# A change to a kernel

A Trainium2 kernel in raw Bass. Each change is traced through the code before it is run; then its result is given, and at the end why.

## The inputs

From the reference program:

~~~python
D_MODEL = 1024
BATCH = 1
SEQ = 256
DEPTH = 1
GRID_W = 64
N_Q_HEADS = 16
N_KV_HEADS = 4
HEAD_DIM = 64
ROPE_THETA = 10000.0
Q_BLOCK = 128
SSD_EXPAND = 2
D_INNER = SSD_EXPAND * D_MODEL
SSD_HEAD_DIM = 64
N_SSD_HEADS = D_INNER // SSD_HEAD_DIM
N_SSD_GROUPS = 4
D_STATE = 128
D_CONV = 5
CHUNK = 128
D_FF = 4 * D_MODEL
EPS = 1e-6
ATTN_Q_DIM = N_Q_HEADS * HEAD_DIM
ATTN_KV_DIM = N_KV_HEADS * HEAD_DIM
CONV_DIM = D_INNER + 2 * N_SSD_GROUPS * D_STATE
D_IN_PROJ = ATTN_Q_DIM + 2 * ATTN_KV_DIM + CONV_DIM + D_INNER + 2 * N_SSD_HEADS + 2 * D_MODEL
CHUNK_2 = 64
QBLK = 128
MIX_WIDTH = D_MODEL
DIFF_QK_DIM = 64
DIFF_V_DIM = 2 * DIFF_QK_DIM
DIFF_HEADS = (MIX_WIDTH // 2) // DIFF_V_DIM
SB_DIM = 64
SB_HEADS = (MIX_WIDTH // 2) // SB_DIM
NUM_BUCKETS = 32
MAX_DISTANCE = 128
D_FF_2 = ((8 * D_MODEL + 3 * 256 - 1) // (3 * 256)) * 256
DIFF_Q_COLS = DIFF_HEADS * 2 * DIFF_QK_DIM
DIFF_V_COLS = DIFF_HEADS * DIFF_V_DIM
SB_COLS = SB_HEADS * SB_DIM
def setup_inputs(seed=0):
    out = dict(first_inputs(seed))
    for name, value in second_inputs(seed + 1).items():
        if name != "x":
            out[name + "_2"] = value
    return out
def setup_inputs(seed=0):
    import zlib
    import numpy as np
    out = dict(_drawn_inputs(seed))
    spreads = {}
    factors = {'norm1_w': 8.0,
     'norm2_w': 5.201,
     'q_norm_w': 8.0,
     'k_norm_w': 8.0,
     'conv_b': 22.338,
     'ssd_D': 200.0,
     'ssd_norm_w': 25.11,
     'q_norm_w_2': 3.34,
     'k_norm_w_2': 3.428,
     'lambda_q1_2': 8.0,
     'lambda_k1_2': 6.873,
     'lambda_q2_2': 200.0,
     'diff_out_norm_w_2': 24.036,
     'lambda_k2_2': 64.0,
     'sb_out_norm_w_2': 26.501,
     'norm2_w_2': 8.0}
    for name, (base, spread) in spreads.items():
        noise = np.random.default_rng([zlib.crc32(name.encode()), seed]).standard_normal(out[name].shape)
        drawn = base * np.exp(spread * noise) if base else spread * noise
        out[name] = __import__('jax').numpy.asarray(drawn.astype(out[name].dtype))
    for name, factor in factors.items():
        out[name] = (out[name] * factor).astype(out[name].dtype)
    return out
~~~

## The kernel

This version passes the check below. Parts that the changes do not touch are left out, as marked.

~~~python
import concourse.bass as bass
from concourse import mybir
from contextlib import ExitStack
import numpy as np
T = 256
P = 128
NT = T // P
D = 1024
KD = D // P
NQ, NKV, HD = 16, 4, 64
DI = 2048
ND = DI // P
NH, NG = 32, 4
HG = NH // NG
CONV = 5
NC_ = (DI + 2 * NG * P) // P
# ... lines 17 to 25 left out
PHASES = (("dt", 1), ("q", 4), ("k", 1), ("v", 1), ("xbc", 12), ("z", 8), ("ga", 4), ("ao", 4),
          ("gs", 4), ("so", 8), ("wo", 4), ("m1", 16), ("m2", 16), ("in2", 12), ("out2", 4),
# ... lines 28 to 57 left out
        ("cos", T), ("sin", T), ("half", 2))
TABS2 = (("sbmask", 3 * P), ("bucket", 512), ("flip", P))
def spans(parts):
    at, out = 0, {}
    for n, k in parts:
        out[n] = (at, at + k)
        at += k
    return out, at
CSPAN, NCOL = spans(COLS)
TSPAN, NTAB = spans(TABS)
T2SPAN, NTAB2 = spans(TABS2)
def transformer_pair(nc, w_dram, x_dram, cols_dram, tabs_dram, tabs2_dram, out_dram):
    f32, f32r = mybir.dt.float32, mybir.dt.float32r
    ACT = mybir.ActivationFunctionType
    ALU = mybir.AluOpType
    AX = mybir.AxisListType
    KB = 1024
    here = [1152]
    def place(name, shape, dt, at=None):
        size = -(-4 * int(np.prod(shape[1:])) // 32) * 32
        if at is None:
            at = here[0]
            here[0] += size
        return nc.alloc_sbuf_tensor_at(name, shape, dt, offset=at)
    raw = place("raw", [P, RING, CW], f32)
    whi = place("whi", [P, RING, CW], f32r)
    wlo = place("wlo", [P, RING, CW], f32r)
    csil = place("csil", [P, KD], f32)
    mod = place("mod", [P, 48], f32)
    mscale = place("mscale", [P, 2 * KD], f32)
    root = place("root", [P, NT], f32)
# ... lines 89 to 96 stand in the diff
    cols = place("cols", [P, NCOL], f32)
    tabs0 = here[0]
    tabs = place("tabs", [P, NTAB], f32)
    dtk = place("dtk", [P, NT, 2 * NH], f32)
# ... lines 101 to 110 stand in the diff
    eb = place("eb", [P, 2 * 512], f32, A0 - 4 * KB)
    ind = place("ind", [P, 2 * NH], f32r, rq0)
    dsel = place("dsel", [P, 2 * HG], f32, rq0 + 4 * 2 * NH)
    csr = place("csr", [P, NT, P], f32r, tabs0 + 4 * TSPAN["gt"][0])
    qt = place("qt", [P, KD, T], f32, A0)
    athi = place("athi", [P, KD, T], f32r, A0)
    atlo = place("atlo", [P, KD, T], f32r, A0 + 8 * KB)
    kvt = place("kvt", [P, 4, T], f32, A0 + 16 * KB)
    vtok = place("vtok", [P, NT, T], f32, A0 + 20 * KB)
    xcv = place("xcv", [P, NC_, T], f32, A0 + 22 * KB)
    sslo = place("sslo", [P, ND, T], f32r, A0 + 22 * KB)
    zt = place("zt", [P, ND, T], f32, A0 + 46 * KB)
    sshi = place("sshi", [P, ND, T], f32r, A0 + 46 * KB)
    xtok = place("xtok", [P, NT, DI], f32, A0 + 62 * KB)
    mghi = place("mghi", [P, KD, T], f32r, A0 + 62 * KB)
    mglo = place("mglo", [P, KD, T], f32r, A0 + 70 * KB)
    btok = place("btok", [P, NT, NG * P], f32, A0 + 78 * KB)
    gsd = place("gsd", [P, KD, T], f32, A0)
    tat = place("tat", [P, KD, T], f32, A0 + 82 * KB)
    TMP = A0 + 90 * KB
    h32 = place("h32", [P, KD, T], f32, A0 + 46 * KB)
    sqx = place("sqx", [P, KD, T], f32, A0 + 54 * KB)
    h0 = place("h0", [P, KD, T], f32, A0 + 54 * KB)
    dtt = place("dtt", [P, NT, 2 * NH], f32, A0 + 62 * KB)
    dte = place("dte", [P, NT, 2 * NH], f32, A0 + 63 * KB)
    dtf = place("dtf", [P, T], f32, A0 + 64 * KB)
# ... lines 137 to 163 left out
    sqn = place("sqn", [P, KD, T], f32, A0 + 82 * KB)
# ... lines 165 to 196 left out
    ctx = ExitStack()
    with ctx:
        banks = [ctx.enter_context(nc.psum_tensor(f"bank{i}", [P, 512], f32)) for i in range(8)]
        gemm_bank, side = banks[:2], banks[2:]
        def use(r):
            return r // RING + 1
        def turned(value, turn, per=TURN):
            return value if turn is None else turn * per + value
        def at_block(buffer, first, n, turn, per):
            if turn is None:
                return buffer[:, first:first + n, :].rearrange("p a t -> p (a t)")
            return buffer[:, bass.ds(turn * per + first, n), :].rearrange("p a t -> p (a t)")
        def sem(name):
            return ctx.enter_context(nc.semaphore(name))
        raw_in = [sem(f"raw_in{i}") for i in range(RING)]
        hi_done = sem("hi_done")
        raw_used = [sem(f"raw_used{i}") for i in range(RING)]
        gemm_done = sem("gemm_done")
        c_in, cols_in, ident_in, tabs_in, tabs2_in, x_in = (
            sem("c_in"), sem("cols_in"), sem("ident_in"), sem("tabs_in"), sem("tabs2_in"), sem("x_in"))
        act_step, dve_step, pool_step = sem("act_step"), sem("dve_step"), sem("pool_step")
        x_new = sem("x_new")
        sq_done = sem("sq_done")
        ss_done = sem("ss_done")
        root_done = sem("root_done")
# ... lines 222 to 227 stand in the diff
        csil_done, modp_done, mod_done = sem("csil_done"), sem("modp_done"), sem("mod_done")
        dtf_done, dtt_done = sem("dtf_done"), sem("dtt_done")
        dtb_done, dtl_done, dta_done, dsum_done, dexp_done, dec_done = (
            sem("dtb_done"), sem("dtl_done"), sem("dta_done"), sem("dsum_done"), sem("dexp_done"),
            sem("dec_done"))
        qkv_out, qsq_done, qss_done, qroot_done, rq_done = (
            sem("qkv_out"), sem("qsq_done"), sem("qss_done"), sem("qroot_done"), sem("rq_done"))
        rqx_done, qbc_done, qn_done, swap_done, qcos_done, qsin_done, qrot_done = (
            sem("rqx_done"), sem("qbc_done"), sem("qn_done"), sem("swap_done"), sem("qcos_done"),
            sem("qsin_done"), sem("qrot_done"))
        vt_done, vtok_done = sem("vt_done"), sem("vtok_done")
        tap0_done, conv_done, silu_done = sem("tap0_done"), sem("conv_done"), sem("silu_done")
        xt_done, xtok_done = sem("xt_done"), sem("xtok_done")
        sc_done, max_done, exp_done, norm_done, pt_done, ptc_done, pv_done, ath_done, atl_done = (
            sem("sc_done"), sem("max_done"), sem("exp_done"), sem("norm_done"), sem("pt_done"),
            sem("ptc_done"), sem("pv_done"), sem("ath_done"), sem("atl_done"))
        z_out, zs_done = sem("z_out"), sem("zs_done")
        cst_done, csr_done, sel_done, bd_done = (
            sem("cst_done"), sem("csr_done"), sem("sel_done"), sem("bd_done"))
        grp_done = sem("grp_done")
        cb_done, cbm_done, segf_done, segb_done, bc_done, sf_out, late_done, eb_done, ebc_done, w_done = (
            sem("cb_done"), sem("cbm_done"), sem("segf_done"), sem("segb_done"), sem("bc_done"),
            sem("sf_out"), sem("late_done"), sem("eb_done"), sem("ebc_done"), sem("w_done"))
        xd_done, st_done, stc_done, yo_done, yd_done, yz_done, ysq_done, sqs_done = (
# ... lines 252 to 295 left out
        uses("m2", 8, x_new, 1, KD)
# ... lines 297 to 334 left out
        def _(pool):
# ... lines 336 to 342 left out
            def rotated(n):
                pool.wait_ge(qsin_done, n + 1)
                pool.wait_ge(qcos_done, n + 1)
                nc.gpsimd.tensor_tensor(out=rope_block(n), in0=rot1[:, n % 2, :], in1=rot2[:, n % 2, :],
                                        op=ALU.add).then_inc(qrot_done, 1)
# ... lines 348 to 352 left out
            def group_halves(i):
                if i >= 2:
                    pool.wait_ge(bc_done, i - 1)
                one = gsel[:, i % NG:i % NG + 1]
                nc.gpsimd.tensor_copy(grp[:, i % 2, HD:2 * HD], bass.AP(
                    tensor=one.tensor, offset=one.offset, ap=[list(one.ap[0]), [0, HD]])).then_inc(grp_done, 1)
            def decayed(i):
                g, t = i % NG, i // NG
# ... lines 361 to 366 left out
            def squares(i):
                g, t = i % NG, i // NG
                pool.wait_ge(ysq_done, i + 1)
                dst = sqs[:, t * P:(t + 1) * P]
                for j in range(4):
# ... lines 372 to 374 left out
                    else:
# ... lines 376 to 379 left out
                        ins = nc.gpsimd.tensor_tensor(out=dst, in0=dst, in1=src, op=ALU.add)
# ... lines 381 to 405 left out
            for i in range(8):
                group_halves(i)
                if i == NG:
                    pool.wait_ge(segf_done, NG)
                    own_rows(1, 0)
                    pool.wait_ge(segb_done, NG)
# ... lines 412 to 421 left out
        def _(act):
# ... lines 423 to 442 left out
            def squares_of(n, b):
                if n > 0:
                    act.wait_ge(x_new, KD * (n - 1) + b + 1)
                dst = sqx if n == 0 else sqn
                nc.scalar.activation(dst[:, b, :], xres[:, b, :], ACT.Square).then_inc(sq_done, 1)
            def root_of(n):
                act.wait_ge(ss_done, n + 1)
                nc.scalar.activation(root[:, :], side[4][:, 0:NT], ACT.Sqrt, bias=epsc[:, 0:1],
                                     scale=1.0 / D).then_inc(root_done, 1)
            def first_parts(n):
                buf = h32 if n == 0 else hn
                for b in range(KD):
                    act.wait_ge(hx_done, KD * n + b + 1)
                    if n == 0:
                        ins = nc.scalar.activation(hhi[:, b, :], buf[:, b, :], ACT.Identity,
                                                   bias=mod[:, b:b + 1], scale=mscale[:, b:b + 1])
                    elif n == 1:
                        ins = nc.scalar.activation(hhi[:, b, :], buf[:, b, :], ACT.Identity,
                                                   bias=mod[:, 24 * n + b:24 * n + b + 1])
# ... lines 462 to 511 left out
            for i in range(13):
                c = FIRST["xbc"] + i
                if i == 1:
                    act.wait_ge(rq_done, 1)
                    nc.scalar.activation(rqx[:, :, :, :], spread(rq[:, :, :], 3, HD), ACT.Copy)\
# ... lines 517 to 611 left out
            def iteration_parts(i):
                g, t = i % NG, i // NG
# ... lines 614 to 618 left out
            def iteration_weights(i):
                g, t = i % NG, i // NG
# ... lines 621 to 661 left out
            nc.scalar.activation(root[:, :], side[4][:, 0:NT], ACT.Sqrt, bias=epsc[:, 0:1],
# ... lines 663 to 691 left out
            for i in range(16):
                split(FIRST["m2"] + i + AHEAD)
# ... lines 694 to 748 left out
            for i in range(12):
# ... lines 750 to 761 left out
                if i == 4:
# ... lines 763 to 771 left out
                    nc.scalar.activation(rqx2[:, :, :, :], spread(rq[:, :, 0:16], 3, HD), ACT.Copy)\
# ... lines 773 to 850 left out
        def _(dve):
# ... lines 852 to 866 left out
            def modulation(i):
# ... lines 868 to 876 left out
                for k in range(4):
                    kb = 4 * half + k
                    w = raw[:, r % RING, k * 512:(k + 1) * 512]
                    if k > 0:
                        after()
                    if kb == 0:
                        ins = nc.vector.tensor_scalar(a, w, csil[:, kb:kb + 1], None, ALU.mult)
                    else:
                        ins = nc.vector.scalar_tensor_tensor(out=a, in0=w, scalar=csil[:, kb:kb + 1],
                                                             in1=a, op0=ALU.mult, op1=ALU.add)
                    if k < 3:
                        step(ins)
                    else:
                        ins.then_inc(raw_used[r % RING], 1)
            def modulation_out(first, n, sums):
                dve.wait_ge(modp_done, sums)
                part = slice(first, first + n)
                nc.vector.tensor_tensor(out=mod[:, part], in0=side[5][:, part], in1=col("bada", first, n),
                                        op=ALU.add).then_inc(mod_done, 1)
            def scales(n):
                at = 8 + 24 * n
                dve.wait_ge(mod_done, 1 + 3 * n)
                nc.vector.scalar_tensor_tensor(out=mscale[:, KD * n:KD * n + KD],
                                               in0=mod[:, at:at + KD], scalar=1.0,
                                               in1=col("n1w" if n == 0 else "n2w", 0, KD),
                                               op0=ALU.add, op1=ALU.mult).then_inc(mod_done, 1)
            def inverse_root(n):
                dve.wait_ge(root_done, n + 1)
# ... lines 905 to 910 stand in the diff
                for b in range(KD + 1):
                    if b < KD:
                        if n < 2:
                            w = mscale[:, KD * n + b:KD * n + b + 1]
                        else:
                            w = col("n1w2" if n == 2 else "n2w2", b)
                        if b == 0 and n < 2:
                            dve.wait_ge(mod_done, 2 + 3 * n)
                        nc.vector.scalar_tensor_tensor(out=buf[:, b, :], in0=xres[:, b, :], scalar=w,
                                                       in1=side[4][:, 0:T], op0=ALU.mult, op1=ALU.mult)\
                          .then_inc(hx_done, 1)
                    if b > 0:
                        a = b - 1
                        dve.wait_ge(h_done, KD * n + a + 1)
                        if n < 2:
                            ins = nc.vector.scalar_tensor_tensor(
                                out=hlo[:, a, :], in0=buf[:, a, :], scalar=mod[:, 24 * n + a:24 * n + a + 1],
                                in1=hhi[:, a, :].bitcast(f32), op0=ALU.add, op1=ALU.subtract)
                        else:
                            ins = nc.vector.tensor_tensor(out=hlo[:, a, :], in0=buf[:, a, :],
                                                          in1=hhi[:, a, :].bitcast(f32), op=ALU.subtract)
                        ins.then_inc(hlo_done, 1)
            step(nc.vector.memset(epsc[:, :], EPS))
            step(nc.vector.memset(onec[:, :], 1.0))
            dve.wait_ge(csil_done, 1)
# ... lines 936 to 943 left out
            step(nc.vector.tensor_scalar(qw8[:, 0:1], col("qw"), HD ** -0.5, None, ALU.mult))
# ... lines 945 to 949 left out
            for b in range(KD + 1):
                if b < KD:
                    dve.wait_ge(hx_done, b + 1)
                    scaled.append(step(nc.vector.tensor_scalar(
                        h0[:, b, :], h32[:, b, :], mscale[:, b:b + 1], mod[:, b:b + 1], ALU.mult, ALU.add)))
# ... lines 955 to 961 left out
            for i in range(6):
                split(FIRST["q"] + i + AHEAD)
                if i == 1:
                    modulation(ADA_FIRST)
                    dve.wait_ge(dtt_done, 1)
                    nc.vector.tensor_tensor(out=dtt[:, :, :], in0=side[4][:, 0:4 * NH].rearrange(
                        "p (t h) -> p t h", t=NT), in1=spread(col("dtb", 0, 2 * NH), 1, NT), op=ALU.add)\
                      .then_inc(dtb_done, 1)
                if i == 3:
                    dve.wait_ge(dtl_done, 1)
                    step(nc.vector.scalar_tensor_tensor(out=dtk[:, :, :], in0=dtt[:, :, :], scalar=0.0,
                                                        in1=dte[:, :, :], op0=ALU.max, op1=ALU.add))
# ... lines 974 to 980 left out
            def block_norm(n):
                dve.wait_ge(qbc_done, n + 1)
                head_norm(n, rope_block(n), col("kw") if n < 2 else qw8[:, 0:1], side[1 + n % 2])
# ... lines 984 to 989 left out
            for i in range(12):
# ... lines 991 to 999 left out
                for k, tap in enumerate((0, 1, 3, 4)):
                    s = tap - CONV // 2
                    lo, hi = max(0, -s), min(T, T - s)
                    for m in range(2):
# ... lines 1004 to 1009 left out
                        ins = nc.vector.scalar_tensor_tensor(
                            out=o, in0=u[:, m * T + lo + s:m * T + hi + s],
                            scalar=col("convw", CONV * f + tap), in1=o, op0=ALU.mult, op1=ALU.add)
# ... lines 1013 to 1016 left out
                if i == 0:
                    dve.wait_ge(qroot_done, 1)
                    nc.vector.reciprocal(rq[:, :, :], rqs[:, :, :]).then_inc(rq_done, 1)
# ... lines 1020 to 1030 left out
                if i == 2:
                    dve.wait_ge(ident_in, 16)
                    dve.wait_ge(rqx_done, 1)
                    nc.vector.tensor_tensor(out=ind[:, :], in0=tab("ident")[:, 0:2 * NH],
                                            in1=tab("ident")[:, 2 * NH:4 * NH], op=ALU.add).then_inc(sel_done, 1)
                    dve.wait_ge(sel_done, 1)
                    nc.vector.tensor_reduce(dsel[:, :].rearrange("p (d h) -> p d h", d=2),
                                            ind[:, :].bitcast(f32).rearrange("p (d g h) -> p d h g", d=2, g=NG),
                                            AX.X, ALU.add).then_inc(sel_done, 1)
                    nc.vector.tensor_reduce(gsel[:, :], ind[:, :].bitcast(f32).rearrange(
                        "p (d g h) -> p g d h", d=2, g=NG), AX.XY, ALU.add, negate=True).then_inc(sel_done, 1)
                    dve.wait_ge(sel_done, 3)
                    nc.vector.tensor_copy(ngsel[:, :], gsel[:, :]).then_inc(sel_done, 1)
# ... lines 1044 to 1099 left out
            def decayed_products(i):
                g, t = i % NG, i // NG
                dve.wait_ge(cbm_done, 2 * i + 2)
                for h in range(HG):
                    dve.wait_ge(kf_done, HG * i + h + 1)
                    step(nc.vector.scalar_tensor_tensor(
                        out=kw_[:, h, :], in0=cbb[:, :],
                        scalar=dtk[:, t, NH + g * HG + h:NH + g * HG + h + 1], in1=kw_[:, h, :],
                        op0=ALU.mult, op1=ALU.add))
# ... lines 1109 to 1112 left out
            def outputs(i):
                g, t = i % NG, i // NG
# ... lines 1115 to 1121 left out
                nc.vector.tensor_tensor(out=y, in0=side[5][:, :], in1=y, op=ALU.add).then_inc(ydr_done, 1)
                dve.wait_ge(ydr_done, i + 1)
                for j in range(4):
                    step(nc.vector.scalar_tensor_tensor(
                        out=y4[:, j, :], in0=xcv[:, 4 * g + j, t * P:(t + 1) * P],
                        scalar=col("ssdd", 4 * g + j), in1=y4[:, j, :], op0=ALU.mult, op1=ALU.add))
# ... lines 1128 to 1139 left out
            def outputs_second(i):
                g, t = i % NG, i // NG
# ... lines 1142 to 1177 left out
            nc.vector.reciprocal(rcol[:, :], root[:, :]).then_inc(srcol_done, 1)
# ... lines 1179 to 1184 left out
            for i in range(8):
                dve.wait_ge(gemm_done, FIRST["so"] + i + 1)
                if i >= 2:
                    dve.wait_ge(mgl_done, i - 1)
                nc.vector.tensor_tensor(out=so32[:, i % 2, :], in0=gemm_bank[(USE["so"] + i) % 2][:, 0:T],
                                        in1=gsd[:, i, :], op=ALU.mult).then_inc(so_out, 1)
                dve.wait_ge(so_out, i + 1)
                nc.vector.tensor_tensor(out=mg32[:, i % 2, :], in0=so32[:, i % 2, :], in1=tat[:, i, :],
                                        op=ALU.add).then_inc(mg_done, 1)
                if i < 7:
                    split(FIRST["so"] + i + 1 + AHEAD)
                dve.wait_ge(mgh_done, i + 1)
                nc.vector.tensor_tensor(out=mglo[:, i, :], in0=mg32[:, i % 2, :],
                                        in1=mghi[:, i, :].bitcast(f32), op=ALU.subtract)\
                  .then_inc(mgl_done, 1)
                if i in (2, 5):
                    modulation(19 if i == 2 else 20)
            def add_block(u, half, b, gate):
                p = gemm_bank[u % 2][:, half * T:(half + 1) * T]
                if gate is None:
                    ins = nc.vector.tensor_tensor(out=xres[:, b, :], in0=p, in1=xres[:, b, :], op=ALU.add)
                else:
                    ins = nc.vector.scalar_tensor_tensor(out=xres[:, b, :], in0=p, scalar=gate,
                                                         in1=xres[:, b, :], op0=ALU.mult, op1=ALU.add)
                ins.then_inc(x_new, 1)
# ... lines 1210 to 1215 stand in the diff
                    add_block(USE["wo"] + i, m, b, mod[:, 16 + b:17 + b])
                if i == 0:
                    modulation(21)
                if i == 1:
                    modulation_out(36, 4, 10)
                    scales(1)
            inverse_root(1)
            dve.wait_ge(sq_done, 2 * KD)
            dve.wait_ge(mgl_done, 8)
            normed(1)
            def squared_chunk(i, turn=None):
                split(FIRST["m1"] + i + AHEAD, turn)
                dve.wait_ge(fr_done, turned(i + 1, turn))
                nc.vector.tensor_tensor(out=ff[:, i % 2, :], in0=fr[:, i % 2, :], in1=fr[:, i % 2, :],
                                        op=ALU.mult).then_inc(ff_done, 1)
                dve.wait_ge(ff_done, turned(i + 1, turn))
                dve.wait_ge(fhi_done, turned(i + 1, turn))
                nc.vector.tensor_tensor(out=at_block(flo, 2 * i, 2, turn, 2 * TURN), in0=ff[:, i % 2, :],
                                        in1=at_block(fhi, 2 * i, 2, turn, 2 * TURN).bitcast(f32),
                                        op=ALU.subtract).then_inc(flo_done, 1)
            for i in range(PEELED):
                squared_chunk(i)
                if i < 2:
                    modulation(22 + i)
            with dve.Fori(0, (SIZE["m1"] - PEELED) // TURN) as turn:
                for i in range(PEELED, PEELED + TURN):
                    squared_chunk(i, turn)
            modulation_out(40, 8, 12)
            dve.wait_ge(mod_done, 6)
            for i in range(16):
# ... lines 1246 to 1251 stand in the diff
            normed(2)
            for k in range(2):
                step(nc.vector.tensor_tensor(out=sp2[:, 0, k * HD:(k + 1) * HD],
                                             in0=col("lq1" if k == 0 else "lq2", 0, HD),
                                             in1=col("lk1" if k == 0 else "lk2", 0, HD), op=ALU.mult))
            after()
            nc.vector.tensor_reduce(sm2[:, 0:2], sp2[:, 0, 0:2 * HD].rearrange("p (k d) -> p k d", k=2),
                                    AX.X, ALU.add).then_inc(lam_done, 1)
            step(nc.vector.tensor_scalar(qw8[:, 1:2], col("qw2"), HD ** -0.5, None, ALU.mult))
            step(nc.vector.tensor_scalar(sm2[:, 80:81], col("dow"), 1.0 - LAMBDA_INIT, None, ALU.mult))
            def map_logits(n):
                h, s = n // 2, n % 4
                dve.wait_ge(ds_done, n + 1)
                if h >= 2:
                    dve.wait_ge(datt_done, h - 1)
                step(nc.vector.tensor_tensor(out=lg[:, s, :], in0=scores_bank("map", n)[:, 0:3 * P],
                                             in1=bias2[:, h, :], op=ALU.add))
                after()
                step(nc.vector.tensor_reduce(sm2[:, 48 + 2 * s:49 + 2 * s], lg[:, s, 0:P], AX.X, ALU.max,
                                             negate=True))
                nc.vector.tensor_reduce(sm2[:, 49 + 2 * s:50 + 2 * s], lg[:, s, P:3 * P], AX.X, ALU.max,
                                        negate=True).then_inc(dmax_done, 1)
            def map_difference(h):
                s = 2 * h % 4
# ... lines 1276 to 1295 left out
            def stick_masked(h):
                dve.wait_ge(sz_done, h + 1)
                nc.vector.scalar_tensor_tensor(out=zm[:, h, :], in0=scores_bank("stick", h)[:, 0:3 * P],
                                               scalar=HD ** -0.5, in1=tab2("sbmask"), op0=ALU.mult,
                                               op1=ALU.add).then_inc(zm_done, 1)
            def softplus(k):
                dve.wait_ge(ln_done, k + 1)
                part = sp2[:, 4 * k:4 * k + 4, :].rearrange("p h t -> p (h t)")
                nc.vector.scalar_tensor_tensor(out=part, in0=zm[:, 4 * k:4 * k + 4, :].rearrange(
                    "p h t -> p (h t)"), scalar=0.0, in1=part, op0=ALU.max, op1=ALU.add).then_inc(sp_done, 1)
# ... lines 1306 to 1310 left out
            def out_sums(n):
# ... lines 1312 to 1316 left out
                nc.vector.tensor_reduce(dst, ysq2[:, n % 2, :].rearrange("p (h d) -> p h d", h=k), AX.X,
                                        ALU.add).then_inc(y2ss_done, 1)
# ... lines 1319 to 1342 left out
            def query_key_norms(h):
                dve.wait_ge(qbc_done, 10 + h + 1)
                for k, (n, w) in enumerate(((h, qw8[:, 1:2]), (4 + h, col("kw2")))):
                    head_norm(n, p2[:, n, :], w, brief_bank("spread", h)[:, k * T:(k + 1) * T])
            def map_part(i):
                for j in range(2):
# ... lines 1349 to 1352 left out
                    nc.vector.tensor_tensor(out=part, in0=gemm_bank[(USE["out2"] + 2 * i + j) % 2][:, :],
                                            in1=part, op=ALU.add).then_inc(xpart_done, 1)
            dve.wait_ge(tabs2_in, 16)
            for i in range(12):
# ... lines 1357 to 1361 left out
                if i == 6:
# ... lines 1363 to 1368 left out
                    step(nc.vector.tensor_scalar(sm2[:, 5:6], sm2[:, 4:5], LAMBDA_INIT, None, ALU.add))
# ... lines 1370 to 1392 left out
                if i == 4:
                    dve.wait_ge(qroot_done, 2)
                    nc.vector.reciprocal(rq[:, :, 0:16], rqs[:, :, 0:16]).then_inc(rq_done, 1)
# ... lines 1396 to 1401 left out
                    map_logits(1)
                if i == 9:
                    map_difference(2)
                    stick_masked(0)
                    stick_masked(1)
                if i == 10:
                    stick_masked(4)
                    stick_masked(5)
                if i == 11:
                    stick_logits(0)
                    stick_logits(1)
            mixed_second(0)
            mixed_second(1)
            map_part(0)
            stick_logits(2)
            softplus(1)
            for h in range(3, SH2):
                stick_logits(h)
            split(FIRST["out2"] + AHEAD)
            out_sums(2)
            out_sums(3)
            out_normed(1)
            map_part(1)
            mixed_second(2)
# ... lines 1426 to 1432 stand in the diff
                        add_block(USE["out2"] + 2 * i + j, m, 4 * i - 8 + 2 * j + m, None)
                    if j == 0:
                        split(FIRST["out2"] + i + AHEAD)
            inverse_root(3)
            normed(3)
            def gated_chunk(i, turn=None):
                split(FIRST["gu"] + i + AHEAD, turn)
                dve.wait_ge(fr_done, turned(16 + i + 1, turn))
                if i >= 2:
                    dve.wait_ge(fhi_done, turned(16 + i - 1, turn))
                nc.vector.tensor_tensor(out=ff[:, i % 2, 0:T], in0=gemm_bank[(USE["gu"] + i) % 2][:, T:2 * T],
                                        in1=fr[:, i % 2, 0:T], op=ALU.mult).then_inc(ff_done, 1)
                dve.wait_ge(fhi_done, turned(16 + i + 1, turn))
                nc.vector.tensor_tensor(out=at_block(flo, i, 1, turn, TURN), in0=ff[:, i % 2, 0:T],
                                        in1=at_block(fhi, i, 1, turn, TURN).bitcast(f32), op=ALU.subtract)\
                  .then_inc(flo_done, 1)
            for i in range(PEELED):
                gated_chunk(i)
            with dve.Fori(0, (SIZE["gu"] - PEELED) // TURN) as turn:
                for i in range(PEELED, PEELED + TURN):
                    gated_chunk(i, turn)
            done = 0
            for i in range(SIZE["dn"]):
                split(FIRST["dn"] + i + AHEAD)
                while done < KD and (22 * (done + 1) - 1) // CB <= i:
                    dve.wait_ge(gemm_done, FIRST["dn"] + i + 1)
                    nc.vector.tensor_tensor(out=oute[:, done, :], in0=gemm_bank[(USE["dn"] + done) % 2][:, 0:T],
                                            in1=xres[:, done, :], op=ALU.add).then_inc(res_done, 1)
                    done += 1
        @block.tensor
        def _(pe):
# ... lines 1464 to 1474 left out
                mm(out, whi[:, c % RING, w], hi[:, kb, :], start, False)
                mm(out, whi[:, c % RING, w], lo[:, kb, :], False, False)
                return mm(out, wlo[:, c % RING, w], hi[:, kb, :], False, stop)
            def half(name, i, m, hi, lo, turn=None):
                c, u = FIRST[name] + i, USE[name] + i
                if m == 0:
                    arrived(c, turn)
                    bank_free(u, turn)
                for kb in range(KD):
                    last = product(c, m * KD + kb, gemm_bank[u % 2][:, m * T:(m + 1) * T], hi, lo, kb,
                                   kb == 0, kb == KD - 1)
                if m == 1:
                    last.then_inc(gemm_done, 1)
            def pairs(name, i, hi, lo, turn=None):
                half(name, i, 0, hi, lo, turn)
                half(name, i, 1, hi, lo, turn)
            def first_pair(name, hi, lo, made, before):
                c, u = FIRST[name], USE[name]
                arrived(c)
                bank_free(u)
                for kb in range(KD):
                    pe.wait_ge(made, before + kb + 1)
                    for m in range(2):
                        last = product(c, m * KD + kb, gemm_bank[u % 2][:, m * T:(m + 1) * T], hi, lo, kb,
# ... lines 1499 to 1510 stand in the diff
                    repeated = bass.AP(tensor=one.tensor, offset=one.offset, ap=[list(one.ap[0]), [0, P]])
                    last = mm(side[4][:, t * P:(t + 1) * P], repeated, tab("ident"))
                last.then_inc(s, 1)
            def modulation(u):
                r = AT["ada", 2 * u + 1]
                pe.wait_ge(raw_used[r % RING], use(r))
                for j in range(4):
                    last = mm(side[5][:, 4 * u + j:4 * u + j + 1], acc[:, u % 2, j * P:(j + 1) * P],
                              onec[:, :])
                last.then_inc(modp_done, 1)
# ... lines 1521 to 1526 stand in the diff
            pe.wait_ge(rcol_done, 1)
            spread_roots(rcol, rb_done)
            modulation(2)
            modulation(3)
            arrived(0)
            o = gemm_bank[0][0:2 * NH, 0:T]
            for kb in range(KD):
                pe.wait_ge(hlo_done, kb + 1)
                w = slice(kb * 2 * NH, (kb + 1) * 2 * NH)
                mm(o, whi[:, 0, w], hhi[:, kb, :], kb == 0, False)
                mm(o, whi[:, 0, w], hlo[:, kb, :], False, False)
                last = mm(o, wlo[:, 0, w], hhi[:, kb, :], False, kb == KD - 1)
            last.then_inc(gemm_done, 1)
            for i in range(6):
                pairs(("q", "q", "q", "q", "k", "v")[i], i if i < 4 else 0, hhi, hlo)
                if i == 0:
                    pe.wait_ge(dtf_done, 1)
                    for t in range(NT):
                        last = nc.tensor.transpose(side[4][:, 2 * NH * t:2 * NH * (t + 1)],
                                                   dtf[0:2 * NH, t * P:(t + 1) * P],
                                                   tab("ident", 2 * NH)[:, 0:2 * NH])
                    last.then_inc(dtt_done, 1)
                if i == 4:
                    pe.wait_ge(dta_done, 1)
# ... lines 1551 to 1668 left out
            def products(i):
                g, t = i % NG, i // NG
# ... lines 1671 to 1673 left out
                mm(side[2][:, 0:P], xcv[:, ND + g, tok], xcv[:, ND + NG + g, tok]).then_inc(cb_done, 1)
# ... lines 1675 to 1686 left out
            def decays(i, d):
                g, t = i % NG, i // NG
# ... lines 1689 to 1698 left out
            def states(i):
                g, t = i % NG, i // NG
# ... lines 1701 to 1703 left out
            def outputs_off(i):
                g, t = i % NG, i // NG
# ... lines 1706 to 1709 left out
                for j in range(4):
                    last = mm(side[3][:, j * P:(j + 1) * P], st[:, j * P:(j + 1) * P],
                              xcv[:, ND + NG + g, tok])
                last.then_inc(yo_done, 1)
            def outputs_own(i):
                g, t = i % NG, i // NG
# ... lines 1716 to 1725 left out
            for k in range(12):
# ... lines 1727 to 1741 left out
                if k == 11:
                    pe.wait_ge(sqs_done, 8)
                    for t in range(NT):
                        last = mm(side[4][:, t:t + 1], sqs[:, t * P:(t + 1) * P], onec[:, :])
# ... lines 1746 to 1749 left out
                if 1 <= k <= 8:
                    states(k - 1)
                    decays(k - 1, 1)
                if 2 <= k <= 9:
                    outputs_own(k - 2)
            pe.wait_ge(sslo_done, 8)
            for i in range(8):
                c, u = FIRST["so"] + i, USE["so"] + i
                arrived(c)
                bank_free(u)
                for kb in range(ND):
                    last = product(c, kb, gemm_bank[u % 2][:, 0:T], sshi, sslo, kb, kb == 0, kb == ND - 1)
                last.then_inc(gemm_done, 1)
                if i == 0:
                    pe.wait_ge(srcol_done, 1)
                    spread_roots(rcol, srb_done)
            for i in range(4):
                if i == 0:
                    first_pair("wo", mghi, mglo, mgl_done, 0)
                else:
                    pairs("wo", i, mghi, mglo)
                if i == 2:
                    pe.wait_ge(mod_done, 4)
                    modulation(10)
# ... lines 1774 to 1784 stand in the diff
                if i == 0:
                    first_pair("m1", hhi, hlo, hlo_done, KD)
                else:
                    pairs("m1", i, hhi, hlo)
                if i == 3:
                    modulation(11)
            with pe.Fori(0, (SIZE["m1"] - PEELED) // TURN) as turn:
                for i in range(PEELED, PEELED + TURN):
                    pairs("m1", i, hhi, hlo, turn)
            def long_sums(name, nkb, made, per):
                for i in range(SIZE[name]):
                    c = FIRST[name] + i
                    arrived(c)
                    for b in range(CB):
                        m, kb = (i * CB + b) // nkb, (i * CB + b) % nkb
                        u = USE[name] + m
                        if kb == 0:
                            bank_free(u)
                        if m == 0 and kb % per == 0:
# ... lines 1804 to 1813 stand in the diff
                j = order.index((kind, n))
                if j >= 2:
                    kind, n = order[j - 2]
                    s, at, per = read[kind]
                    pe.wait_ge(s, at + per * (n + 1))
            def scores_free(kind, n):
                pool_free(SCORES, SCORES_READ, kind, n)
            def brief_free(kind, n):
                pool_free(BRIEF, BRIEF_READ, kind, n)
            def stick_scores(h):
                rows = slice((h % 2) * HD, (h % 2 + 1) * HD)
                q, k = p2[rows, 12 + h // 2, :], p2[rows, 16 + h // 2, :]
                scores_free("stick", h)
                pe.wait_ge(in2_out, 9 + h // 4)
                o = scores_bank("stick", h)
                mm(o[:, 0:T], k[:, 0:P], q)
                mm(o[:, T:3 * P], k[:, P:T], q[:, P:T]).then_inc(sz_done, 1)
            def stick_sums(h):
                brief_free("sums", h)
                pe.wait_ge(sp_done, h // 4 + 1)
                o = brief_bank("sums", h)
                mm(o[:, 0:T], tab("ge"), sp2[:, h, 0:T], True, False)
                mm(o[:, P:T], tab("ones"), sp2[:, h, T:3 * P], False, True)
                mm(o[:, T:3 * P], tab("ge"), sp2[:, h, T:3 * P]).then_inc(cs_done, 1)
            def stick_outputs(h):
# ... lines 1839 to 1944 left out
                    map_scores(6)
                    map_scores(7)
                    map_outputs(0)
                if i == 9:
                    map_weights(2)
                    map_outputs(1)
                    stick_scores(2)
                    stick_scores(3)
                if i == 10:
                    map_outputs(2)
                    map_outputs(3)
                    stick_scores(6)
                    stick_scores(7)
            def half_sums(i, hi, lo, first):
                c = FIRST["out2"] + i
                arrived(c)
                for b in range(CB):
                    m, kb = b // 4, b % 4
                    u = USE["out2"] + 2 * i + m // 2
                    if b in (0, 2):
                        pe.wait_ge(mxl_done, first // 2 + b // 2 + 1)
                    if b % 8 == 0:
                        bank_free(u)
                    last = product(c, b, gemm_bank[u % 2][:, (m % 2) * T:(m % 2 + 1) * T], hi, lo, first + kb,
# ... lines 1969 to 1977 stand in the diff
            mixed_feature_major(0)
            mixed_feature_major(1)
            values_token_major(2)
            values_token_major(3)
            half_sums(0, mdhi, mdlo, 0)
            for h in range(2, SH2):
                stick_sums(h)
            pe.wait_ge(ar_done, SH2)
            for h in range(SH2):
                stick_outputs(h)
            half_sums(1, mdhi, mdlo, 0)
            mixed_feature_major(2)
# ... lines 1990 to 1997 stand in the diff
                if i == 0:
                    first_pair("gu", hhi, hlo, hlo_done, 3 * KD)
                else:
                    pairs("gu", i, hhi, hlo)
            with pe.Fori(0, (SIZE["gu"] - PEELED) // TURN) as turn:
                for i in range(PEELED, PEELED + TURN):
                    pairs("gu", i, hhi, hlo, turn)
            long_sums("dn", FF2 // P, 16, 1)
def constants():
    i = np.arange(P)
    out, out2 = np.zeros((P, NTAB), np.float32), np.zeros((P, NTAB2), np.float32)
    def put(name, a):
        into, (s, e) = (out, TSPAN[name]) if name in TSPAN else (out2, T2SPAN[name])
        into[:a.shape[0], s:e] = a
    put("ident", np.eye(P))
    put("le", i[:, None] <= i[None, :])
    put("ge", i[:, None] >= i[None, :])
    put("gt", i[:, None] > i[None, :])
    put("lt", i[:, None] < i[None, :])
    put("ones", np.ones((P, P)))
    put("half", i[:, None] // HD == np.arange(2)[None, :])
    swap = np.zeros((P, P))
    for m in range(P):
        if m % 32 < 16:
# ... lines 2022 to 2047 left out
def kernel(**inputs):
# ... lines 2049 to 2056 left out
    sizes = np.cumsum([NQ * HD, NKV * HD, NKV * HD, DI + 2 * NG * P, DI, 2 * NH, 2 * D])
# ... lines 2058 to 2107 left out
~~~

## The check

Each version is built for the chip and then run in the instruction-level simulator with its race detector on. The run must end, and the outputs must be finite and agree with the reference within bounds. A version can fail by a data race, a semaphore race, a deadlock, NaN or inf, wrong values, a read of memory that it has not written, or a refusal by the build. The simulator fills memory that was never written with NaN and refuses most reads of bytes that still belong to an earlier tile. The race detector takes semaphore waits and drains, with what follows from them, as order. Queue order serves between TensorE's matmuls and transposes, except in the row-tile case below; on another engine it does not order a compute instruction's write after an earlier compute instruction's read, whatever the distance. It also counts as data races, when nothing orders them, two engines on one PSUM bank and 32-partition quadrant, reads included; two matmuls from different row tiles of one tiling mode into one bank and quadrant; and two Pool instructions in which different Q7 cores both read or both write the same 16 partitions, the cores being counted from each operand's start partition. A wait on an engine's compute instruction covers its earlier compute instructions. Most reads of SBUF or PSUM bytes last written under another tensor's name are refused, padding included.

## Change 1, to the kernel above

~~~diff
--- before.py
+++ after.py
@@ -89,8 +89,8 @@
     rcol = place("rcol", [P, NT], f32)
     qw8 = place("qw8", [P, 2], f32)
     epsc = place("epsc", [P, 1], f32)
-    onec = place("onec", [P, 1], f32)
-    gsel = place("gsel", [P, NG], f32)
+    rq0 = here[0]
+    rq = place("rq", [P, NT, 20], f32)
     hhi = place("hhi", [P, KD, T], f32r)
     hlo = place("hlo", [P, KD, T], f32r)
     xres = place("xres", [P, KD, T], f32)
@@ -101,10 +101,10 @@
     dta = place("dta", [P, NT, 2 * NH], f32)
     aneg = place("aneg", [P, 2 * NH], f32)
     dec = place("dec", [P, NT, NH], f32)
-    rq0 = here[0]
-    rq = place("rq", [P, NT, 20], f32)
+    onec = place("onec", [P, 1], f32)
     rqs = place("rqs", [P, NT, 20], f32)
     grp = place("grp", [P, 2, 3 * HD], f32r)
+    gsel = place("gsel", [P, NG], f32)
     ngsel = place("ngsel", [P, NG], f32r)
     acc = place("acc", [P, 2, 512], f32)
     A0 = here[0]
@@ -222,6 +222,7 @@
         rcol_done = sem("rcol_done")
         rb_done = sem("rb_done")
         rbc_done = sem("rbc_done")
+        run_done = sem("run_done")
         hx_done = sem("hx_done")
         h_done = sem("h_done")
         hlo_done = sem("hlo_done")
@@ -905,6 +906,14 @@
                 if n > 0:
                     dve.wait_ge(rb_done, n)
                 nc.vector.reciprocal(rcol[:, :], root[:, :]).then_inc(rcol_done, 1)
+            RUN = {1: 5, 2: 6, 3: 5}
+            def running_square(n, b):
+                dve.wait_ge(sq_done, KD * n + b + 1)
+                done = sum(RUN[j] for j in range(1, n)) + b
+                if b > 1:
+                    dve.wait_ge(run_done, done - 1)
+                nc.vector.tensor_tensor(out=sqn[:, 0, :], in0=sqn[:, b, :], in1=sqn[:, 0, :], op=ALU.add)\
+                  .then_inc(run_done, 1)
             def normed(n):
                 buf = hn
                 dve.wait_ge(rb_done, n + 1)
@@ -1210,6 +1219,8 @@
             dve.wait_ge(mod_done, 3)
             for i in range(4):
                 split(FIRST["wo"] + i + AHEAD)
+                for b in range(max(1, 2 * i - 2), 2 * i):
+                    running_square(1, b)
                 dve.wait_ge(gemm_done, FIRST["wo"] + i + 1)
                 for m in range(2):
                     b = 2 * i + m
@@ -1246,6 +1257,8 @@
                 split(FIRST["m2"] + i + AHEAD)
                 if i % 2:
                     b = i // 2
+                    if b >= 2:
+                        running_square(2, b - 1)
                     dve.wait_ge(gemm_done, FIRST["m2"] + i + 1)
                     add_block(USE["m2"] + b, 0, b, mod[:, 40 + b:41 + b])
             inverse_root(2)
@@ -1426,7 +1439,13 @@
             mixed_second(3)
             split(FIRST["out2"] + 1 + AHEAD)
             for i in range(2, 4):
+                if i == 3:
+                    for b in range(1, 4):
+                        running_square(3, b)
                 for j in range(2):
+                    if i == 3 and j == 1:
+                        running_square(3, 4)
+                        running_square(3, 5)
                     s, n = ((half_done, i + 1), (gemm_done, FIRST["out2"] + i + 1))[j]
                     dve.wait_ge(s, n)
                     for m in range(2):
@@ -1499,12 +1518,17 @@
                                        kb == 0 and m == 0, kb == KD - 1 and m == 1)
                 last.then_inc(gemm_done, 1)
             def block_squares(n, b):
-                pe.wait_ge(sq_done, KD * n + b + 1)
                 for t in range(NT):
                     last = mm(side[4][:, t:t + 1], (sqx if n == 0 else sqn)[:, b, t * P:(t + 1) * P],
                               onec[:, :], b == 0 and t == 0, b == KD - 1 and t == NT - 1)
                 if b == KD - 1:
                     last.then_inc(ss_done, 1)
+            def running_squares(n, runs, rest):
+                pe.wait_ge(run_done, runs)
+                block_squares(n, 0)
+                for b in rest:
+                    pe.wait_ge(sq_done, KD * n + b + 1)
+                    block_squares(n, b)
             def spread_roots(column, s):
                 for t in range(NT):
                     one = column[:, t:t + 1]
@@ -1521,6 +1545,7 @@
             pe.wait_ge(dve_step, 2)
             modulation(0)
             for b in range(KD):
+                pe.wait_ge(sq_done, b + 1)
                 block_squares(0, b)
             modulation(1)
             pe.wait_ge(ident_in, 16)
@@ -1774,11 +1799,7 @@
                 if i == 0:
                     pe.wait_ge(ydr_done, 8)
                     modulation(9)
-                else:
-                    block_squares(1, 2 * i - 2)
-                    block_squares(1, 2 * i - 1)
-            block_squares(1, 6)
-            block_squares(1, 7)
+            running_squares(1, 5, (6, 7))
             pe.wait_ge(rcol_done, 2)
             spread_roots(rcol, rb_done)
             for i in range(PEELED):
@@ -1804,10 +1825,8 @@
                             pe.wait_ge(flo_done, made + kb // per + 1)
                         last = product(c, b, gemm_bank[u % 2][:, 0:T], fhi, flo, kb, kb == 0, kb == nkb - 1)
                     last.then_inc(gemm_done, 1)
-                    if name == "m2" and i % 2 == 0 and i > 0:
-                        block_squares(2, i // 2 - 1)
             long_sums("m2", FF1 // P, 0, 2)
-            block_squares(2, KD - 1)
+            running_squares(2, 11, (7,))
             pe.wait_ge(rcol_done, 3)
             spread_roots(rcol, rb_done)
             def pool_free(order, read, kind, n):
@@ -1969,9 +1988,6 @@
                                    kb == 0, kb == 3)
                     if b == 7:
                         last.then_inc(half_done, 1)
-                        if i == 3:
-                            for k in range(4):
-                                block_squares(3, k)
                 last.then_inc(gemm_done, 1)
             pe.wait_ge(dmax_done, 2 * DH2)
             pe.wait_ge(zm_done, SH2)
@@ -1990,8 +2006,7 @@
             mixed_feature_major(3)
             half_sums(2, hhi, hlo, 4)
             half_sums(3, hhi, hlo, 4)
-            for b in range(4, KD):
-                block_squares(3, b)
+            running_squares(3, 16, (6, 7))
             pe.wait_ge(rcol_done, 4)
             spread_roots(rcol, rb_done)
             for i in range(PEELED):
~~~

### Trace

1. The diff in order.
 - Layout, small columns: `onec` [P,1] and `gsel` [P,4] leave the space before `hhi`; `rq0 = here[0]` and `rq` [P,2,20] take it.
 - Layout, later part: `rq0`/`rq` leave; `onec` comes before `rqs`, and `gsel` follows `grp`.
 - New semaphore `run_done`.
 - New DVE `running_square(n, b)`: `sqn[:, 0, :] += sqn[:, b, :]`, RUN {1:5, 2:6, 3:5}.
 - DVE calls in the wo loop, the m2 loop and the out2 loop.
 - PE: `block_squares` loses its wait; new `running_squares`; the n=0 loop gains `pe.wait_ge(sq_done, b + 1)`.
 - PE: interleaved `block_squares` calls in wo, m2 and out2 are replaced by `running_squares(1, 5, (6, 7))`, `(2, 11, (7,))`, `(3, 16, (6, 7))`, all on `side[4]`.

2. Layout sizes. `place` rounds 4 × elements per partition up to 32 bytes. `rq` takes 4·2·20 = 160 bytes, already a multiple of 32. `onec` takes 32, `gsel` 32, `rqs` 160. Let R be the new `rq0`: `rq` holds R..R+160, and `hhi`, placed next without `at`, begins at R+160. The total of `here[0]` is unchanged, since the same buffers are placed, so A0 does not move.

3. Users of `rq0` by address. Two unchanged lines remain: `ind = place("ind", [P, 2 * NH], f32r, rq0)` and `dsel = place("dsel", [P, 2 * HG], f32, rq0 + 4 * 2 * NH)`. `ind` is 4·64 = 256 bytes at R..R+256; `dsel` is 4·16 = 64 bytes at R+256..R+320. Before the change the 320 bytes were exactly `rq` (160) plus `rqs` (160). What holds R+160..R+320 now? It is the start of `hhi`: columns 0 to 39 of `hhi[:, 0, :]`. `ind` covers `hhi[:, 0, 0:24]` and `dsel` covers `hhi[:, 0, 24:40]`.

4. Is `hhi` dead when `ind` is written? The write is in the DVE xbc loop at i == 2: `nc.vector.tensor_tensor(out=ind[:, :], ...)`, after `ident_in` and `rqx_done`. `hhi` holds the high part of the first normalized input. PE reads it for dt and for q, k, v (`pairs(..., hhi, hlo)`). The xbc matmul lines are left out, but xbc is a projection of the same input and its DVE taps read the GEMM results of those chunks; the next printed writer of `hhi` is `first_parts(1)`, after wo. Chunks xbc 3 to 12, z, ga and gs come after and still need it. So the buffer is live.

5. Order between that write and PE. The DVE waits at i = 2 concern `rqx_done` (ACT), `ident_in` (DMA) and already completed chunks. PE chunk xbc 3 begins once its weights have arrived and its bank is free; with two GEMM banks that bank is the one of chunk 1. PE can therefore be in chunk 3 while DVE is still doing the taps of chunk 2. `half` reads `hi[:, kb, :]` with kb = 0 for m = 0 and again for m = 1, so columns 0 to 39 are read twice per chunk. No printed wait makes DVE await chunk 3, and neither `sel_done` nor `rqx_done` can cover PE reads of a later chunk. The engines run in parallel and synchronize only by semaphores, as the Trainium skill's architecture page says. The DVE write of `ind`, and the next one of `dsel`, are unordered with PE reads of `hhi`. If a read of `hhi` came later instead, it would meet bytes last written as `ind` or `dsel`, which is a refused read. Either way the overlap is hit.

6. The moved `onec` and `gsel`. `onec` is now in the area of former `rq`; does anything address it by `rq0`? `rq0` has moved, so `ind` no longer lies there. Its memset stands before `step` 2, and PE waits `dve_step, 2`. `gsel` is fresh space between `grp` and `ngsel`. Both are clean.

7. Counts of `running_square`, n = 1. i = 0: `range(1, 0)`, empty. i = 1: b = 1, waits `sq_done` 10, increments `run_done` to 1. i = 2: b = 2, 3. i = 3: b = 4, 5, reaching 5. The squares need `x_new` b+1; blocks 4, 5 are added at i = 2, before the wait at i = 3. Each b > 1 waits `run_done` done−1, which orders the in-place chain on DVE. PE waits 5 and then takes blocks 0, 6, 7: all eight squares are counted once.

8. n = 2. b = 2..7 calls `running_square(2, 1..6)`. First done = 6, last 11, matching PE's 11, then block 7. Block b−1 was added two trips earlier. n = 3: b = 1, 2, 3 before j = 0 of i = 3, with blocks 0..3 added at i = 2; b = 4, 5 at j = 1 after blocks 4, 5 at j = 0. Total 16, then blocks 6, 7. The positions of ACT's squares in its queue are left out, but these DVE waits ask only for squares whose `x_new` is already issued.

9. Reuse of `sqn[:, 0, :]`. ACT's `squares_of(2, 0)` waits `x_new` 9, a DVE add that follows `gemm_done` of m2, thus after PE's read of `sqn` for n = 1 and DVE's own runs. Closed by `act.wait_ge(x_new, KD * (n - 1) + b + 1)`. PE on `side[4]` starts only at b == 0, t == 0, which clears the bank bits once; columns 0 and 1 accumulate over three blocks or two, and `ss_done` still rises at b = 7. Operands are fp32 in SBUF, legal for DVE.

10. Weighing. The running sums balance. The layout move does not: `ind` and `dsel` stayed tied to `rq0` and now lie 160 bytes into `hhi`, while PE is reading it for the projections. The first clash is DVE's write of `ind` in xbc trip 2 against PE's unordered reads of `hhi[:, 0, :]`. Wrong values would follow if it were not caught. The forecast is a data race.

Verdict before the run: it fails with a data race (chance of passing: 4 in 100).

### Result

The version failed with a data race.

~~~text
RaceCondition: Single-core race (core 0)
WRITE(ind_76) without proper synchronization with prior op READ(hhi_60) which is PE instruction #553, but this WRITE is only synchronized with PE instructions through #524.
Prior Instruction I-4462 :  PE Matmult out=[dt.float32@bank0_set+256:[[512, 128], [1, 256]]] in=[dt.float32r@hhi_60_set:[[2048, 128], [1, 256]], dt.float32r@wlo_51_set+3072:[[6144, 128], [1, 128]]] start_tensor_calc=False stop_tensor_calc=False tile_size=(128, 128) tile_position=(0, 0) 
Current Instruction I-2021 : DVE TensorTensor wait:S[rqx_done]>=1 out=[dt.float32r@ind_76_set:[[64, 128], [1, 64]]] in=[dt.float32@tabs_64_set:[[1410, 128], [1, 64]], dt.float32@tabs_64_set+64:[[1410, 128], [1, 64]]] op=AluOpType.add  update:S[sel_done]++1
~~~

## Trying a fix

Steps 3 to 5 found this fault: the WRITE of `ind_76` is step 3's overlap on `hhi`, and PE #553 reads `hhi_60` block 0 beyond the ordered #524. `ind` and `dsel` need 320 dead bytes at `rq0`; `rqs` beside the moved `rq` restores them.

~~~diff
--- before.py
+++ after.py
@@ -92,4 +92,5 @@
     rq0 = here[0]
     rq = place("rq", [P, NT, 20], f32)
+    rqs = place("rqs", [P, NT, 20], f32)
     hhi = place("hhi", [P, KD, T], f32r)
     hlo = place("hlo", [P, KD, T], f32r)
@@ -103,5 +104,4 @@
     dec = place("dec", [P, NT, NH], f32)
     onec = place("onec", [P, 1], f32)
-    rqs = place("rqs", [P, NT, 20], f32)
     grp = place("grp", [P, 2, 3 * HD], f32r)
     gsel = place("gsel", [P, NG], f32)
~~~

With `rq` and `rqs` adjacent, the 256 bytes of `ind` and 64 of `dsel` end exactly where `hhi` begins, and their aliases are those of the working kernel. The same buffers are placed, so the total and `A0` stay. The counts of `run_done`, 5, 11 and 16, balance. The remaining risk is a left-out placement tied to `rq0`, or a left-out position of ACT's squares that the new DVE waits meet. Both look small. Chance of passing: 89 in 100.

The patched version passed the check.

The run confirms that the overlap was the fault and that the running sums pass the simulator; the patched version was not run on a chip. It cures the fault: `ind` and `dsel` again lie on `rq` and `rqs`. No wait is added, and `rq` keeps its new place. It gives up only the change's separation of `rq` and `rqs`. Another place to mend is the mark: `rq0` and `rq` could return to stand before `rqs`, behind `dec`.

## Why change 1 failed

The deciding rule comes from the code: a buffer placed at a fixed address overlaps whatever now follows its mark. Before the change, `rqs` stood directly behind `rq`, so both buffers at `rq0` lay on bytes that were free once `rqx_done` had come. That wait covers ACT's read of `rq` and says nothing of PE's later matmuls.

A chip would be harmed: engines order only through semaphores, as the Trainium skill's architecture page states, and any later projection of the same input would multiply selector values in place of activations (not run).

The trace in hindsight. The forecast was right, by the real cause. Steps 3 to 5 decided it, and the message confirms the writer, the buffer and PE as reader.

Step 5 is false in "columns 0 to 39 are read twice per chunk": `product` issues two matmuls on `hi[:, kb, :]`, with `whi` and with `wlo`, so over two halves block 0 is read four times per chunk. The reported read is a `wlo` one.

Step 4 is false in "xbc 3 to 12": `("xbc", 12)` in `PHASES` gives twelve chunks, which are 0 to 11 in the trace's own numbering, so those after chunk 2 are 3 to 11. The argument does not depend on it. Step 4 also rested on left-out `xbc` matmul lines; the message shows a full-width matmul reading `hhi`. The patched version keeps the running sums, which supports steps 7 to 9 for the simulator.

To carry over. When a change moves a buffer or an address mark such as `rq0`, list every buffer placed at that mark, add up its bytes, and check what now lies under its whole span and who still reads it.
